# A change to a kernel

A Trainium2 kernel in raw Bass. Each change is traced through the code before it is run; then its result is given, and at the end why.

## The inputs

From the reference program:

~~~python
D_MODEL = 1024
BATCH = 1
SEQ = 1024
DEPTH = 1
DEC_BATCH = 8
DEC_SEQ = 1
PAST_LEN = 2048
PAGE_SIZE = 128
HEAD_DIM = 64
N_HEADS = D_MODEL // HEAD_DIM
N_KV_HEADS = 4
GROUP = N_HEADS // N_KV_HEADS
D_ATTN = N_HEADS * HEAD_DIM
D_KV = N_KV_HEADS * HEAD_DIM
D_RNN = D_MODEL
RNN_BLOCKS = 16
RNN_BLOCK = D_RNN // RNN_BLOCKS
RNN_CONV = 4
RG_C = 8.0
D_FF = ((8 * D_MODEL // 3 + 127) // 128) * 128
FFN_CONV = 3
META_TOKENS = 16
BLOCK = 128
EPS = 1e-6
SB_SCALE = 1.0 / math.sqrt(HEAD_DIM)
SB_BIAS_INIT = -8.0
D_IN = D_ATTN + 2 * D_KV + 2 * D_RNN + 2 * D_MODEL
SPLITS = (D_ATTN, D_ATTN + D_KV, D_ATTN + 2 * D_KV, D_ATTN + 2 * D_KV + D_RNN,
          D_ATTN + 2 * D_KV + 2 * D_RNN)
kernel_name = 'hybrid_stickbreak_rglru_convffn_step'
~~~

The reference program's inputs, by name, type and shape:

~~~text
x_prompt: float32 [1, 1024, 1024]
x_sample: float32 [8, 1, 1024]
cache_k: float32 [1, 160, 128, 4, 64]
cache_v: float32 [1, 160, 128, 4, 64]
page_table: int32 [8, 16]
state_rnn_h: float32 [1, 8, 1024]
state_rnn_conv: float32 [1, 8, 3, 1024]
state_ffn_conv: float32 [1, 8, 2, 5632]
meta_tokens: float32 [16, 1024]
g_mix: float32 [1, 1024]
w_in: float32 [1, 1024, 5632]
sb_bias: float32 [1, 16]
w_rnn_conv: float32 [1, 4, 1024]
b_rnn_conv: float32 [1, 1024]
w_rgate: float32 [1, 16, 64, 64]
b_rgate: float32 [1, 1024]
w_igate: float32 [1, 16, 64, 64]
b_igate: float32 [1, 1024]
rglru_lambda: float32 [1, 1024]
w_out: float32 [1, 1024, 1024]
g_ffn: float32 [1, 1024]
w_up: float32 [1, 1024, 5632]
w_ffn_conv: float32 [1, 3, 5632]
b_ffn_conv: float32 [1, 5632]
w_down: float32 [1, 2816, 1024]
g_final: float32 [1024]
~~~

## The kernel

This version passes the check below. Parts that the changes do not touch are left out, as marked.

~~~python
import concourse.bass as bass
from concourse import mybir
from contextlib import ExitStack
F32, F32R, BF16, I32 = mybir.dt.float32, mybir.dt.float32r, mybir.dt.bfloat16, mybir.dt.int32
ALU, ACT = mybir.AluOpType, mybir.ActivationFunctionType
P = 128
D = 1024
KT = D // P
SEQ, META, DEC = 1024, 16, 8
HD, HEADS, KVH = 64, 16, 4
PROMPT = META + SEQ
FIRST = DEC
LAST = DEC + PROMPT
COLS = 1050
CHUNKS = 3
CW = COLS // CHUNKS
TILES = 9
HEAD_ROWS = DEC + META
K_COL, V_COL, XR_COL, GR_COL, GA_COL, GB_COL = 1024, 1280, 1536, 2560, 3584, 4608
DFF = 2816
FT = DFF // P
EPS = 1e-6
PAGES, PAGE, N_PHYS = 16, 128, 160
R_CONVSTATE, R_H0, R_CONVW, R_CONVB, R_BR, R_BI, R_LAM, R_GMIX, R_GFFN, N_ROWS = 0, 24, 32, 36, 37, 38, 39, 40, 41, 42
F_STATE, F_W, F_B, F_ROWS = 0, 16, 19, 20
def token_tile(t):
    return (0, HEAD_ROWS) if t == 0 else (HEAD_ROWS + P * (t - 1), P)
def tiles_for_chunk(c):
    return next(t + 1 for t in range(TILES) if t == TILES - 1 or sum(token_tile(t)) >= CW * (c + 1))
def nth(turn, per_turn, index, credit=0):
    return turn * per_turn + (index + 1 + credit)
class Chain:
    def __init__(self, eng, sem):
        self.eng, self.sem, self.base, self.n = eng, sem, 0, 0
    def turn(self, base, i, per_turn):
        self.base, self.n = base + i * per_turn, 0
    def mark(self, ins):
        ins.then_inc(self.sem, 1)
        self.n += 1
    def step(self, ins):
        self.mark(ins)
        self.eng.wait_ge(self.sem, self.base + self.n)
def project(pe, out, w_hi, w_lo, x_hi, x_lo, col):
    return project_part(pe, out, w_hi, w_lo, x_hi, x_lo, col, 0, KT)
def project_part(pe, out, w_hi, w_lo, x_hi, x_lo, col, k0, k1):
    last = None
    for k in range(k0, k1):
        for w, x in ((w_hi, x_hi), (w_hi, x_lo), (w_lo, x_hi)):
            last = pe.matmul(out, w[:, k, :], x[:, k, col:col + CW],
                             start=(k == 0 and w is w_hi and x is x_hi), stop=(k == KT - 1 and w is w_lo))
    return last
def phase_qkv(nc, g, sem):
    ctx = ExitStack()
    with ctx:
        sb = lambda name, shape, dt=F32: ctx.enter_context(nc.sbuf_tensor(name, shape, dt))
        pb = lambda name, shape: ctx.enter_context(nc.psum_tensor(name, shape, F32))
# ... lines 57 to 106 left out
        with nc.Block() as block:
            @block.sync
            def _(sp):
                def load_w(slot, index, col):
                    sp.wait_ge(w_lo_ready, index)
                    sp.dma_start(w_raw[:, slot, :, :], w_view[:, :, bass.ds(col, P)]).then_inc(w_in[slot], 16)
                sp.sem_inc(q_stored[0], 32)
                sp.sem_inc(q_stored[1], 32)
                for r, n, src in ((R_CONVSTATE, 24, g.state_rnn_conv.rearrange("o s j d -> (o s j) d")),
                                  (R_H0, 8, g.state_rnn_h[0]), (R_CONVW, 4, g.w_rnn_conv[0]),
# ... lines 117 to 134 left out
                with sp.Fori(0, KT // 2, 1) as i:
                    for s in range(2):
                        load_w(s, nth(i, 2, s) + 2, i * (2 * P) + (2 + s) * P)
                        sp.wait_ge(q_cols, nth(i, 2, s))
                        for h in range(2):
                            sp.dma_start(g.q_scr[bass.ds(i * 4 + 2 * s + h, 1), 0:HD, :].rearrange("a p c -> p (a c)"),
                                         q_stage[HD * h:HD * (h + 1), s, FIRST:LAST]).then_inc(q_stored[s], 16)
                for n in (10, 11):
                    load_w(n % 2, n + 1, P * n)
                for j in range(2):
                    sp.wait_ge(proj_out, 2 + CHUNKS * (KT + j + 1))
                    for h in range(2):
                        sp.dma_start(g.k_scr[2 * j + h, :, :],
                                     kv_ch[HD * h:HD * (h + 1), j, FIRST:LAST]).then_inc(k_stored, 16)
                for t in range(TILES):
                    sp.wait_ge(kv_out, t + 1)
# ... lines 151 to 172 left out
            def _(pool):
                pool.sem_inc(w_lo_ready, 2)
                pool.memset(g.ident[:, :], 0.0).then_inc(consts, 1)
                pool.memset(g.tri[:, :], 1.0).then_inc(consts, 1)
# ... lines 177 to 188 left out
                def low_part(slot, index):
                    pool.wait_ge(w_hi_ready, index)
                    pool.tensor_tensor(w_lo[:, slot, :, :], w_raw[:, slot, :, :],
                                       w_hi[:, slot, :, :].bitcast(F32), ALU.subtract).then_inc(w_lo_ready, 1)
# ... lines 193 to 196 left out
            def _(act):
                own = Chain(act, act_step)
                act.sem_inc(proj_out, 2)
                def square(t):
                    _, nr = token_tile(t)
                    act.wait_ge(x_in[t], 32 if t == 0 else 16)
                    if t >= 2:
                        act.wait_ge(squared, t - 1)
                    act.activation(junk[0:nr, t % 2, :], x_tok[0:nr, t, :], ACT.Square,
                                   accum_out=stat[0:nr, 0, t:t + 1]).then_inc(squared, 1)
                def high_part(slot, chunks, turn):
                    act.wait_ge(w_in[slot], turn)
                    act.wait_ge(proj_done, chunks)
                    act.activation(w_hi[:, slot, :, :], w_raw[:, slot, :, :], ACT.Copy).then_inc(w_hi_ready, 1)
# ... lines 211 to 225 left out
                def evacuate(bank, index, out, scale):
                    act.wait_ge(proj_done, index + 6)
                    act.activation(out, proj[:, bank, 0:CW], ACT.Copy, scale=scale).then_inc(proj_out, 1)
# ... lines 229 to 306 left out
            def _(pe):
                pe.sem_inc(proj_done, 6)
                pe.wait_ge(consts, 3)
                pe.wait_ge(rows_in, 16 * 9)
# ... lines 311 to 325 left out
                def tile(slot, index, first_chunk, base):
                    pe.wait_ge(w_lo_ready, index + 2)
                    for c in range(CHUNKS):
                        n = first_chunk + c
                        pe.wait_ge(proj_out, base + n + 1)
                        last = project(pe, proj[:, n % 2, 0:CW], w_hi[:, slot], w_lo[:, slot],
                                       g.n_hi, g.n_lo, CW * c)
                        last.then_inc(proj_done, 1)
# ... lines 334 to 345 left out
BLOCK_ORDER = (8, 0, 7, 1, 6, 2, 5, 3, 4)
UNITS = tuple((a, b) for a in range(2) for b in BLOCK_ORDER)
SLOTS = len(UNITS)
Z_AT = (0, 1040, 1056, 0, 144, 928, 1200, 0, 400, 928, 0, 16, 928, 1072, 0, 272, 1040, 1440)
Z_RING = 1968
Z_BANK_AT = {0: 1040, 1: 1024, 2: 1024, 3: 1024}
LAG = 2
SUMS_RING = 2096
def unit(s):
    a, b = UNITS[s]
    return (a, b, 0, META, META) if b == 0 else (a, b, META + P * (b - 1), P, META + P * b)
def key_groups(b):
    blocks = [(m, META + P * (m - 1), P) for m in range(1, b + 1)] + [(0, 0, META)]
    return [blocks[n:n + 4] for n in range(0, len(blocks), 4)]
GROUPS_TO = [0]
for _, _b in UNITS:
    GROUPS_TO.append(GROUPS_TO[-1] + len(key_groups(_b)))
GROUPS = GROUPS_TO[-1]
CHUNK_ORDER = [(w, c) for w in ("xr", "ga", "gr") for c in range(CHUNKS)] + \
    [("rg", 0), ("gb", 0), ("ig", 0), ("rg", 1), ("gb", 1), ("ig", 1), ("rg", 2), ("gb", 2), ("ig", 2)]
STEPS_EARLY = (8, 8, 6, 6, 6, 6, 6, 6, 6, 6, 4, 4)
PLACES = []
# ... lines 368 to 377 left out
def chunks_of(s):
    return [n for place in PLACES[s] for n, _, k1 in place if k1 == KT]
def keys_of(s):
    return unit(s)[4] if 0 <= s < SLOTS else 0
def soft_at(s):
    return 0 if s % 2 == 0 else SUMS_RING - keys_of(s)
def pos_at(s):
    at = keys_of(s) if s % 2 == 0 else keys_of(s + 1)
    assert at + keys_of(s) <= (SUMS_RING - keys_of(s + 1) if s % 2 == 0 else soft_at(s))
    return at
def score_banks(s):
    at = Z_BANK_AT.get(unit(s)[1], 0)
    return set(range(at // 512, (at + keys_of(s) - 1) // 512 + 1))
def phase_mix(nc, g, sem):
    ctx = ExitStack()
    with ctx:
        sb = lambda name, shape, dt=F32: ctx.enter_context(nc.sbuf_tensor(name, shape, dt))
        pb = lambda name, shape: ctx.enter_context(nc.psum_tensor(name, shape, F32))
        w_raw = sb("b_w_raw", [P, 2, KT, P])
        w_hi = sb("b_w_hi", [P, 2, KT, P], F32R)
        w_lo = sb("b_w_lo", [P, 2, KT, P], F32R)
        q_in = sb("b_q_in", [HD + 1, 2, PROMPT])
        k_in = sb("b_k_in", [HD + 1, PROMPT])
        v_in = sb("b_v_in", [P, TILES, HD])
        z = sb("b_z", [P, Z_RING])
        sums = sb("b_sums", [P, SUMS_RING])
        never = sb("b_never", [P, P], BF16)
        ident_b = sb("b_ident_b", [P, P], BF16)
        w_t = sb("b_w_t", [P, 2, 4, P])
        xr = sb("b_xr", [P, COLS])
        xc = sb("b_xc", [P, COLS])
        gr = sb("b_gr", [P, COLS])
        gb = sb("b_gb", [P, COLS])
        rg = sb("b_rg", [P, COLS])
        ig = sb("b_ig", [P, COLS])
        gate_w = sb("b_gate_w", [P, 2, P])
        pc = sb("b_pc", [P, N_ROWS])
        rc = sb("b_rc", [P, 4])
        page = sb("b_page", [P, 2, 2, KVH * HD])
        k_t = sb("b_k_t", [P, 4, P])
        zd = sb("b_zd", [P, HEADS, PAGES])
        softd = sb("b_softd", [P, HEADS, PAGES])
        posd = sb("b_posd", [P, HEADS, PAGES])
        spd = sb("b_spd", [P, HEADS, PAGES + 1])
        laterd = sb("b_laterd", [P, HEADS, PAGES + 1])
        vacc = sb("b_vacc", [P, 2, 8])
        p_proj = pb("b_p_proj", [P, 2, 512])
        p_z = pb("b_p_z", [P, 3 * 512])
        p_wt = pb("b_p_wt", [P, 4, P])
        p_av = pb("b_p_av", [P, 512])
        p_kt = pb("b_p_kt", [P, 512])
        p_zd = p_av[:, 256:512].rearrange("p (h n) -> p h n", n=PAGES)
        p_td = p_kt[:, 0:256].rearrange("p (h n) -> p h n", n=PAGES)
        p_vd = p_kt[:, 0:16].rearrange("p (a h) -> p a h", a=2)
        w_in = [sem(f"b_w_in{s}") for s in range(2)]
        q_arr = [sem(f"b_q_arr{s}") for s in range(2)]
        k_arr, v_arr, gw_arr = sem("b_k_arr"), sem("b_v_arr"), sem("b_gw_arr")
        page_arr = [sem(f"b_page_arr{s}") for s in range(2)]
        page_used = sem("b_page_used")
        inits = sem("b_inits")
        w_hi_ready = sem("b_w_hi_ready")
        w_lo_ready = sem("b_w_lo_ready")
        proj_done = sem("b_proj_done")
        proj_out = sem("b_proj_out")
        qk_done = sem("b_qk_done")
        z_copied = sem("b_z_copied")
        pos_done = sem("b_pos_done")
        soft_done = sem("b_soft_done")
        summed = sem("b_summed")
        arg_ready = sem("b_arg_ready")
        w_ready = sem("b_w_ready")
        wt_turned = sem("b_wt_turned")
        wt_out = sem("b_wt_out")
        av_group = sem("b_av_group")
        av_out = sem("b_av_out")
        kt_out = sem("b_kt_out")
        zd_done = sem("b_zd_done")
        zd_read = sem("b_zd_read")
        posd_done = sem("b_posd_done")
        softd_done = sem("b_softd_done")
        laterd_done = sem("b_laterd_done")
        td_done = sem("b_td_done")
        argd_ready = sem("b_argd_ready")
        wd_ready = sem("b_wd_ready")
        vd_added = sem("b_vd_added")
        att_out = sem("b_att_out")
        xc_ready = sem("b_xc_ready")
        tail_done = sem("b_tail_done")
        tail_act = sem("b_tail_act")
        act_step = sem("b_act_step")
        dve_step = sem("b_dve_step")
        gated = sem("b_gated")
        root_used = sem("b_root_used")
        masks = sem("b_masks")
        passed = sem("b_passed")
        w_view = g.w_in.rearrange("o (k p) c -> p (o k) c", p=P)
        T_GR, T_GA, T_GB, T_R, T_I, T_Y, T_SQRT, T_LN, T_A, T_RS, TAIL = range(11)
        with nc.Block() as block:
            @block.sync
            def _(sp):
                def load_w(slot, index, col):
                    sp.wait_ge(w_lo_ready, index)
                    sp.dma_start(w_raw[:, slot, :, :], w_view[:, :, bass.ds(col, P)]).then_inc(w_in[slot], 16)
                def load_pages(i, j):
                    cache = g.cache_k if j < 8 else g.cache_v
                    numbers = [sp.value_load(g.table[0:1, bass.ds(i * PAGES + (2 * (j % 8) + n), 1)],
                                             min_val=0, max_val=N_PHYS - 1) for n in range(2)]
                    sp.wait_ge(page_used, nth(i, 16, j))
                    for n in range(2):
                        src = cache[0].rearrange("n t h d -> n t (h d)")[bass.ds(numbers[n], 1), :, :]
                        sp.dma_start(page[:, j % 2, n, :], src.rearrange("a t c -> (a t) c"))\
                          .then_inc(page_arr[j % 2], 16)
                def load_q(i, a):
                    sp.wait_ge(qk_done, nth(i, SLOTS, 9 * a + 8))
                    sp.dma_start(q_in[:, a, :], g.q_scr[bass.ds(i * 2 + a, 1), :, :]
                                 .rearrange("a p c -> p (a c)")).then_inc(q_arr[a], 16)
                load_w(0, 1, XR_COL)
                sp.wait_ge(inits, 7)
                with sp.Fori(0, KT, 1) as i:
                    group = i // 2
                    load_q(i, 0)
                    load_pages(i, 0)
                    load_q(i, 1)
                    sp.dma_start(k_in[0:HD, :], g.k_scr[bass.ds(group, 1), :, :]
                                 .rearrange("a p c -> p (a c)")).then_inc(k_arr, 16)
                    load_w(1, nth(i, 4, 1), i * P + GA_COL)
                    sp.wait_ge(av_group, nth(i, GROUPS, GROUPS - 1))
                    sp.dma_start(v_in[0:META, 0, :], g.v_scr[0:META, bass.ds(group * HD, HD)]).then_inc(v_arr, 16)
                    sp.dma_start(v_in[:, 1:TILES, :], g.v_scr[META:PROMPT, bass.ds(group * HD, HD)]
                                 .rearrange("(t p) d -> p t d", p=P)).then_inc(v_arr, 16)
                    load_pages(i, 1)
                    sp.wait_ge(proj_done, nth(i, SLOTS, SLOTS - 1))
                    for n, w in ((0, g.w_rgate), (1, g.w_igate)):
                        for h in range(2):
                            sp.dma_start(gate_w[HD * h:HD * (h + 1), n, HD * h:HD * (h + 1)],
                                         w[0, bass.ds(i * 2 + h, 1), :, :].rearrange("a p c -> p (a c)"))\
                              .then_inc(gw_arr, 16)
                    load_w(0, nth(i, 4, 2), i * P + GR_COL)
                    for j in range(2, 16):
                        load_pages(i, j)
                        if j == 2:
                            load_w(1, nth(i, 4, 3), i * P + GB_COL)
                        if j == 6:
                            load_w(0, nth(i, 4, 4), i * P + (XR_COL + P))
            @block.gpsimd
            def _(pool):
                pool.sem_inc(w_lo_ready, 2)
                for n, (part, value) in enumerate(((z[:, 0:P], 0.0), (gate_w[:, :, :], 0.0), (k_in[HD:HD + 1, :], 1.0),
                                                   (xc[:, LAST:COLS], 0.0), (zd[:, :, :], 0.0),
                                                   (spd[:, :, PAGES:PAGES + 1], 0.0))):
                    if n:
                        pool.wait_ge(inits, n)
                    pool.memset(part, value).then_inc(inits, 1)
                pool.affine_select(out=z[:, 0:P], in_=z[:, 0:P], compare_op=ALU.is_gt, fill=-1e30, base=0,
                                   pattern=[[-1, P]], channel_multiplier=1).then_inc(inits, 1)
                def low_part(slot, index):
                    pool.wait_ge(w_hi_ready, index)
                    pool.tensor_tensor(w_lo[:, slot, :, :], w_raw[:, slot, :, :],
                                       w_hi[:, slot, :, :].bitcast(F32), ALU.subtract).then_inc(w_lo_ready, 1)
                low_part(0, 1)
                with pool.Fori(0, KT, 1) as i:
                    for t in range(4):
                        low_part((t + 1) % 2, nth(i, 4, t + 1))
            @block.scalar
            def _(act):
                own = Chain(act, act_step)
                act.sem_inc(proj_out, 2)
                def high_part(slot, chunks, turns):
                    act.wait_ge(w_in[slot], turns)
                    act.wait_ge(proj_done, chunks)
                    act.activation(w_hi[:, slot, :, :], w_raw[:, slot, :, :], ACT.Copy).then_inc(w_hi_ready, 1)
                def tail_step(i, out, in_, func, after=None, **kw):
                    if after is not None:
                        act.wait_ge(tail_act, nth(i, TAIL, after))
                    act.activation(out, in_, func, **kw).then_inc(tail_act, 1)
                def gates(i):
                    ga = g.mix[:, bass.ds(i + 1, 1), :].rearrange("p a c -> p (a c)")
                    act.wait_ge(proj_out, nth(i, SLOTS, SLOTS - 2, 2))
                    tail_step(i, gr[:, :], gr[:, :], ACT.Gelu_apprx_tanh)
                    tail_step(i, ga, ga, ACT.Tanh, scale=0.5)
                    tail_step(i, gb[:, :], gb[:, :], ACT.Tanh, scale=0.5)
                    tail_step(i, rg[:, :], rg[:, :], ACT.Tanh, bias=rc[:, 2:3], scale=0.5)
                def tail(i):
                    act.wait_ge(proj_out, nth(i, SLOTS, SLOTS - 1, 2))
                    tail_step(i, ig[:, :], ig[:, :], ACT.Tanh, bias=rc[:, 3:4], scale=0.5)
                    act.wait_ge(gated, nth(i, 1, 0))
                    tail_step(i, gr[:, :], rg[:, :], ACT.Tanh, T_R, bias=rc[:, 1:2], scale=rc[:, 1:2])
                    tail_step(i, xr[:, :], gr[:, :], ACT.Sqrt, T_Y, scale=2.0)
                    act.preload_act_table_set("natural_log_exp_and_others")
                    tail_step(i, gr[:, :], gr[:, :], ACT.Ln, T_SQRT, bias=1.0)
                def late_tail(i, s):
                    if s == 0:
                        tail_step(i, rg[:, :], rg[:, :], ACT.Exp, bias=rc[:, 0:1], scale=rc[:, 0:1])
                    if s == 1:
                        tail_step(i, gr[:, :], gr[:, :], ACT.Exp, T_LN, scale=-0.5)
# ... lines 573 to 577 left out
                def slots(i, first):
                    own.turn(0, i, 2 * SLOTS + 2)
                    for s in range(SLOTS + LAG):
                        if s in (1, 4, 8, 12):
                            t = s // 4
                            high_part((t + 1) % 2, nth(i, SLOTS, SLOTS - 1) if t == 0
                                      else nth(i, SLOTS, 3 * t - 1, SLOTS), 16 * (nth(i, 2, (0, 1, 1, 2)[t])))
                        if s < SLOTS:
                            a, b, q0, nq, nk = unit(s)
                            zs, so = z[0:nq, Z_AT[s]:Z_AT[s] + nk], sums[0:nq, soft_at(s):soft_at(s) + nk]
                            act.wait_ge(z_copied, nth(i, SLOTS, s, 2))
                            act.wait_ge(summed, nth(i, SLOTS, s))
                            own.step(act.activation(so, zs, ACT.Abs))
                            own.step(act.activation(so, so, ACT.Exp, scale=-1.0))
                            act.activation(so, so, ACT.Ln, bias=1.0).then_inc(soft_done, 1)
                        if 1 <= s <= SLOTS:
                            a, b, q0, nq, nk = unit(s - 1)
                            zs = z[0:nq, Z_AT[s - 1]:Z_AT[s - 1] + nk]
                            act.wait_ge(arg_ready, nth(i, SLOTS, s - 1, 1))
                            act.activation(zs, zs, ACT.Exp).then_inc(w_ready, 1)
                        if s == SLOTS + 1:
                            gates(i)
                        for n in chunks_of(s):
                            what, c = CHUNK_ORDER[n]
                            cols = slice(CW * c, CW * (c + 1))
                            if what == "ga":
                                out = g.mix[:, bass.ds(i + 1, 1), cols].rearrange("p a c -> p (a c)")
                            else:
                                out = {"xr": xr, "gr": gr, "gb": gb, "rg": rg, "ig": ig}[what][:, cols]
                            if n == 0 and not first:
                                act.wait_ge(root_used, nth(i, 1, 0) - 1)
                            if n == 6 and not first:
                                act.wait_ge(tail_done, nth(i, 1, 0) - 1)
                            act.wait_ge(proj_done, nth(i, SLOTS, n, SLOTS))
                            act.activation(out, p_proj[:, n % 2, 0:CW], ACT.Copy).then_inc(proj_out, 1)
                        if not first:
                            late_tail(i - 1, s)
                        if s == 8:
                            act.wait_ge(zd_read, nth(i, 1, 0))
                            own.step(act.activation(softd[:, :, :], zd[:, :, :], ACT.Abs))
                            own.step(act.activation(softd[:, :, :], softd[:, :, :], ACT.Exp, scale=-1.0))
                            act.activation(softd[:, :, :], softd[:, :, :], ACT.Ln, bias=1.0).then_inc(softd_done, 1)
                        if s == 11:
                            act.wait_ge(argd_ready, nth(i, 1, 0))
                            act.activation(zd[:, :, :], zd[:, :, :], ACT.Exp).then_inc(wd_ready, 1)
                    assert own.n == 2 * SLOTS + 2
                    tail(i)
                slots(0, True)
                with act.Fori(1, KT, 1) as i:
                    slots(i, False)
                for s in range(2):
                    late_tail(KT - 1, s)
            @block.vector
            def _(dve):
                own = Chain(dve, dve_step)
                for s, n in ((z_copied, 2), (summed, 2), (arg_ready, 1), (wt_out, 1), (av_out, 1),
                             (vd_added, 1)):
                    dve.sem_inc(s, n)
                dve.wait_ge(inits, 7)
                dve.wait_ge(masks, 2)
                def turn_out(i, s, n):
                    a, b, q0, nq, nk = unit(s)
                    q = GROUPS_TO[s] + n
                    blocks = key_groups(b)[n]
                    full = [m for m, _, size in blocks if size == P]
                    dve.wait_ge(wt_turned, nth(i, GROUPS, q, GROUPS))
                    dve.wait_ge(av_group, nth(i, GROUPS, q - 2, GROUPS))
                    if full and len(blocks) > len(full):
                        dve.tensor_copy(w_t[:, q % 2, 0:len(full), 0:nq], p_wt[:, 0:len(full), 0:nq])
                    if len(blocks) > len(full):
                        r = len(full)
                        dve.tensor_copy(w_t[0:META, q % 2, r, 0:nq], p_wt[0:META, r, 0:nq]).then_inc(wt_out, 1)
                    else:
                        dve.tensor_copy(w_t[:, q % 2, 0:len(full), 0:nq], p_wt[:, 0:len(full), 0:nq])\
                           .then_inc(wt_out, 1)
                def values_out(i, s):
                    a, b, q0, nq, nk = unit(s)
                    dve.wait_ge(av_group, nth(i, GROUPS, GROUPS_TO[s + 1] - 1, GROUPS))
                    rows = slice(HD * a, HD * (a + 1))
                    dve.tensor_copy(g.mix[rows, bass.ds(i, 1), FIRST + q0:FIRST + q0 + nq]
                                    .rearrange("p a c -> p (a c)"),
                                    p_av[rows, P * (s % 2):P * (s % 2) + nq]).then_inc(av_out, 1)
                def conv(i, s):
                    cw = lambda j: pc[:, R_CONVW + j:R_CONVW + j + 1]
                    cb = pc[:, R_CONVB:R_CONVB + 1]
                    if s == 4:
                        own.mark(dve.tensor_copy(pc[:, :], g.par[:, bass.ds(i, 1), :].rearrange("p a r -> p (a r)")))
                        own.mark(dve.tensor_copy(rc[:, :], g.rates[:, :, bass.ds(i, 1)].rearrange("p r a -> p (r a)")))
                        dve.wait_ge(proj_out, nth(i, SLOTS, 2, 2))
                        own.mark(dve.tensor_copy(g.x_out[:, bass.ds(i, 1), 0:DEC].rearrange("p a c -> p (a c)"),
                                                 xr[:, 0:DEC]))
                        own.step(dve.tensor_copy(g.x_out[:, bass.ds(i, 1), DEC:DEC + 3].rearrange("p a c -> p (a c)"),
                                                 xr[:, LAST - 3:LAST]))
                        own.step(dve.tensor_scalar(xc[:, 0:DEC], xr[:, 0:DEC], cw(3), cb, ALU.mult, ALU.add))
                        for j in range(3):
                            own.step(dve.scalar_tensor_tensor(xc[:, 0:DEC], pc[:, R_CONVSTATE + j:R_CONVSTATE + 24:3],
                                                              cw(j), xc[:, 0:DEC], ALU.mult, ALU.add))
                    if s == 5:
                        own.step(dve.memset(xr[:, FIRST - 3:FIRST], 0.0))
                        own.step(dve.tensor_scalar(xc[:, FIRST:LAST], xr[:, FIRST:LAST], cw(3), cb,
                                                   ALU.mult, ALU.add))
                    if s in (7, 8, 10):
                        j = {7: 2, 8: 1, 10: 0}[s]
                        ins = dve.scalar_tensor_tensor(xc[:, FIRST:LAST], xr[:, FIRST - 3 + j:LAST - 3 + j], cw(j),
                                                       xc[:, FIRST:LAST], ALU.mult, ALU.add)
                        if j:
                            own.step(ins)
                        else:
                            ins.then_inc(xc_ready, 1)
                CONV_STEPS = 8 + 2 + 2
                def decode(i, s):
                    if s < 8:
                        dve.wait_ge(page_used, nth(i, 16, s, 2))
                        if s:
                            dve.wait_ge(zd_done, nth(i, 8, s - 1))
                        dve.tensor_copy(k_t[:, :, :].rearrange("p a c -> p (a c)"), p_kt[:, :]).then_inc(kt_out, 1)
                    if s == 8:
                        dve.wait_ge(zd_done, nth(i, 8, 7))
                        dve.tensor_tensor(zd[:, :, :], p_zd,
                                          g.bias_all[:, :].unsqueeze(2).to_broadcast([P, HEADS, PAGES]),
                                          ALU.add).then_inc(zd_read, 1)
                        dve.wait_ge(zd_read, nth(i, 1, 0))
                        dve.tensor_scalar(posd[:, :, :], zd[:, :, :], 0.0, None, ALU.max).then_inc(posd_done, 1)
                        dve.wait_ge(posd_done, nth(i, 2, 0))
                    if s == 9:
                        dve.wait_ge(softd_done, nth(i, 1, 0))
                        dve.tensor_tensor(spd[:, :, 0:PAGES], softd[:, :, :], posd[:, :, :],
                                          ALU.add).then_inc(posd_done, 1)
                        dve.wait_ge(posd_done, nth(i, 2, 1))
                        flat = lambda x: x[:, :, :].rearrange("p h n -> p (h n)")
                        n = HEADS * (PAGES + 1)
                        dve.tensor_tensor_scan(flat(laterd)[:, 0:n - 1][:, ::-1],
                                               flat(g.page_mask)[:, 0:n - 1][:, ::-1],
                                               flat(spd)[:, 1:n][:, ::-1], 0.0,
                                               ALU.mult, ALU.add).then_inc(laterd_done, 1)
                    if s == 10:
                        dve.wait_ge(td_done, nth(i, 1, 0))
                        dve.tensor_tensor(zd[:, :, :], zd[:, :, :], p_td, ALU.subtract).then_inc(argd_ready, 1)
                    if s >= 12:
                        dve.wait_ge(page_used, nth(i, 16, s - 4, 2))
                        if s == 12:
                            dve.tensor_copy(vacc[:, :, :], p_vd).then_inc(vd_added, 1)
                        else:
                            dve.tensor_tensor(vacc[:, :, :], vacc[:, :, :], p_vd, ALU.add).then_inc(vd_added, 1)
                        dve.wait_ge(vd_added, nth(i, 8, s - 12, 1))
                def decode_values_out(i):
                    for pair in range(2):
                        for half in range(2):
                            for odd in range(2):
                                t0 = 4 * pair + 2 * half
                                last = dve.tensor_copy(g.att_dec[HD * odd:HD * (odd + 1), t0:t0 + 2, bass.ds(i, 1)],
                                                vacc[HD * half:HD * (half + 1), pair,
                                                     4 * half + odd:4 * half + odd + 3:2].unsqueeze(2))
                    last.then_inc(att_out, 1)
                    dve.wait_ge(att_out, nth(i, 1, 0))
                def tail(i):
                    dve.wait_ge(tail_act, nth(i, TAIL, T_GB))
                    dve.scalar_tensor_tensor(gb[:, :], gb[:, :], 1.0, gr[:, :], ALU.add, ALU.mult).then_inc(gated, 1)
                def late_tail(i, s):
                    here = g.mix[:, bass.ds(i, 1), :].rearrange("p a c -> p (a c)")
                    ga = g.mix[:, bass.ds(i + 1, 1), :].rearrange("p a c -> p (a c)")
                    if s == 0:
                        dve.wait_ge(tail_act, nth(i, TAIL, T_I))
                        own.step(dve.scalar_tensor_tensor(ig[:, :], ig[:, :], 1.0, xc[:, :], ALU.add, ALU.mult))
                        dve.wait_ge(tail_act, nth(i, TAIL, T_SQRT))
                        dve.scalar_tensor_tensor(ig[:, :], ig[:, :], 0.5, xr[:, :], ALU.mult, ALU.mult)\
                           .then_inc(root_used, 1)
                        dve.wait_ge(av_out, nth(i, SLOTS, SLOTS - 1, 1))
                        own.mark(dve.tensor_scalar(g.gate_dec[:, bass.ds(i, 1), :].rearrange("p a c -> p (a c)"),
                                                   ga[:, 0:DEC], 1.0, None, ALU.add))
                    if s == 1:
                        own.mark(dve.scalar_tensor_tensor(here[:, FIRST:LAST], ga[:, FIRST:LAST], 1.0,
                                                          here[:, FIRST:LAST], ALU.add, ALU.mult))
                        dve.wait_ge(root_used, nth(i, 1, 0))
                        dve.wait_ge(tail_act, nth(i, TAIL, T_RS))
                        own.step(dve.tensor_tensor(ig[:, :], ig[:, :], gr[:, :], ALU.mult))
                    if s == 3:
                        own.mark(dve.tensor_tensor_scan(ig[:, FIRST:LAST], rg[:, FIRST:LAST], ig[:, FIRST:LAST], 0.0,
                                                        ALU.mult, ALU.add))
                        own.step(dve.tensor_tensor(rg[:, 0:DEC], rg[:, 0:DEC], pc[:, R_H0:R_H0 + DEC], ALU.mult))
                        own.step(dve.tensor_tensor(ig[:, 0:DEC], ig[:, 0:DEC], rg[:, 0:DEC], ALU.add))
                        own.mark(dve.tensor_copy(g.h_out[:, bass.ds(i, 1), 0:DEC].rearrange("p a c -> p (a c)"),
                                                 ig[:, 0:DEC]))
                        own.step(dve.tensor_copy(g.h_out[:, bass.ds(i, 1), DEC:DEC + 1].rearrange("p a c -> p (a c)"),
# ... lines 762 to 765 left out
                    if s == 5:
                        dve.tensor_tensor(here[:, FIRST:LAST], gb[:, FIRST:LAST], here[:, FIRST:LAST],
                                          ALU.add).then_inc(tail_done, 1)
                TAIL_STEPS, LATE_STEPS = 0, 11
# ... lines 770 to 786 left out
                            dve.tensor_copy(zs, p_z[0:nq, zp:zp + nk]).then_inc(z_copied, 1)
                        if 1 <= s <= SLOTS:
                            u = s - 1
                            a, b, q0, nq, nk = unit(u)
                            zs = z[0:nq, Z_AT[u]:Z_AT[u] + nk]
                            so = sums[0:nq, soft_at(u):soft_at(u) + nk]
                            pos = sums[0:nq, pos_at(u):pos_at(u) + nk]
                            dve.wait_ge(z_copied, nth(i, SLOTS, u, 2))
                            dve.wait_ge(arg_ready, nth(i, SLOTS, u))
                            dve.tensor_scalar(pos, zs, 0.0, None, ALU.max).then_inc(pos_done, 1)
                            dve.wait_ge(pos_done, nth(i, SLOTS, u))
                            dve.wait_ge(soft_done, nth(i, SLOTS, u))
                            dve.tensor_tensor_scan(pos[:, ::-1], so[:, ::-1], pos[:, ::-1], 0.0, ALU.add, ALU.add)\
                               .then_inc(summed, 1)
                        if groups > 1:
                            turn_out(i, v, 1)
                        if 1 <= s <= SLOTS:
                            dve.wait_ge(summed, nth(i, SLOTS, u, 2))
                            dve.tensor_tensor(zs, zs, pos, ALU.subtract).then_inc(arg_ready, 1)
                        if groups > 2:
                            turn_out(i, v, 2)
                        if groups:
                            values_out(i, v)
                        decode(i, s)
                        if not first:
                            late_tail(i - 1, s)
                        conv(i, s)
                    tail(i)
                    assert own.n == CONV_STEPS + TAIL_STEPS + (0 if first else LATE_STEPS), own.n
                    decode_values_out(i)
                slots(0, True)
                with dve.Fori(1, KT, 1) as i:
                    slots(i, False)
                own.turn(KT * (CONV_STEPS + TAIL_STEPS + LATE_STEPS) - LATE_STEPS, 0, 0)
                for s in (0, 1, 3, 4, 5):
                    late_tail(KT - 1, s)
                dve.wait_ge(tail_done, KT)
                own.step(dve.tensor_tensor(g.gate_dec[:, :, :], g.gate_dec[:, :, :], g.att_dec[:, :, :],
                                           ALU.mult))
                own.step(dve.tensor_tensor(g.mix[:, 0:KT, 0:DEC], g.mix[:, 0:KT, 0:DEC], g.gate_dec[:, :, :],
                                           ALU.add))
            @block.tensor
            def _(pe):
                for s, n in ((proj_done, SLOTS), (qk_done, SLOTS), (wt_turned, GROUPS), (av_group, GROUPS),
                             (page_used, 2)):
                    pe.sem_inc(s, n)
                pe.wait_ge(masks, 2)
                def scores(i, s):
                    a, b, q0, nq, nk = unit(s)
                    zp = Z_BANK_AT.get(b, 0)
                    if s == 0:
                        pe.wait_ge(k_arr, 16 * nth(i, 1, 0))
                    if s % 9 == 0:
                        pe.wait_ge(q_arr[a], 16 * nth(i, 1, 0))
                    alone = s == 0 or score_banks(s) & score_banks(s - 1)
                    pe.wait_ge(z_copied, nth(i, SLOTS, s + 1 if alone else s))
                    diagonal = zp + nk - nq
                    c = zp
                    while c < zp + nk:
                        e = min(zp + nk, (c // 512 + 1) * 512)
                        m = max(c, diagonal)
                        last = pe.matmul(p_z[0:nq, c:e], q_in[:, a, q0:q0 + nq], k_in[:, c - zp:e - zp],
                                         start=True, stop=m >= e)
                        if m < e:
                            last = pe.matmul(p_z[0:nq, m:e], ident_b[0:nq, 0:nq],
                                             never[0:nq, m - diagonal:e - diagonal], start=False, stop=True)
                        c = e
                    last.then_inc(qk_done, 1)
                def turn(i, s, n):
                    a, b, q0, nq, nk = unit(s)
                    q = GROUPS_TO[s] + n
                    if n == 0:
                        pe.wait_ge(w_ready, nth(i, SLOTS, s))
                    pe.wait_ge(wt_out, nth(i, GROUPS, q))
                    if b == 0:
                        pe.sem_inc(passed, 1)
                    for r, (m, k0, size) in enumerate(key_groups(b)[n]):
                        last = pe.transpose(p_wt[0:size, r, 0:nq], z[0:nq, Z_AT[s] + k0:Z_AT[s] + k0 + size],
                                            g.ident[0:nq, 0:nq])
                    last.then_inc(wt_turned, 1)
                def values(i, s, n):
                    a, b, q0, nq, nk = unit(s)
                    q = GROUPS_TO[s] + n
                    groups = key_groups(b)
                    if s == 0 and n == 0:
                        pe.wait_ge(v_arr, 32 * nth(i, 1, 0))
                    if n == 0:
                        pe.wait_ge(av_out, nth(i, SLOTS, s))
                    if n == 0 and s == 9 - LAG:
                        pe.wait_ge(zd_read, nth(i, 1, 0))
                    pe.wait_ge(wt_out, nth(i, GROUPS, q, 1))
                    for r, (m, k0, size) in enumerate(groups[n]):
                        last = pe.matmul(p_av[HD * a:HD * (a + 1), P * (s % 2):P * (s % 2) + nq],
                                         v_in[0:size, m, :], w_t[0:size, q % 2, r, 0:nq],
                                         start=(n == 0 and r == 0), stop=(m == 0))
                    last.then_inc(av_group, 1)
                def decode(i, s):
                    if 1 <= s <= 8:
                        j = s - 1
                        pe.wait_ge(kt_out, nth(i, 8, j))
                        if s > LAG:
                            pe.wait_ge(av_out, nth(i, SLOTS, s - LAG))
                        for n in range(2):
                            for pair in range(2):
                                last = pe.matmul(p_zd[:, 8 * pair:8 * (pair + 1), 2 * j + n], k_t[:, 2 * n + pair, :],
                                                 g.q_block[:, pair, bass.ds(i, 1), :].rearrange("p a h -> p (a h)"),
                                                 start=True, stop=True)
                        last.then_inc(zd_done, 1)
                    if s < 8:
                        pe.wait_ge(page_arr[s % 2], 32 * nth(i, 8, s // 2))
                        if s == 0:
                            pe.wait_ge(vd_added, nth(i, 8, -1, 1))
                        for n in range(2):
                            for pair in range(2):
                                r = 2 * n + pair
                                last = pe.transpose(p_kt[:, P * r:P * (r + 1)],
                                                    page[:, s % 2, n, P * pair:P * (pair + 1)], g.ident[:, :])
                        last.then_inc(page_used, 1)
                    if s == 10:
                        pe.wait_ge(laterd_done, nth(i, 1, 0))
                        pe.matmul(p_td, g.tri[:, :], spd[:, :, 0:PAGES], start=True, stop=False)
                        pe.matmul(p_td, g.ones[:, :], laterd[:, :, 0:PAGES], start=False, stop=True)\
                          .then_inc(td_done, 1)
                    if s >= 12:
                        j = s - 12
                        if j == 0:
                            pe.wait_ge(wd_ready, nth(i, 1, 0))
                        else:
                            pe.wait_ge(vd_added, nth(i, 8, j - 1, 1))
                        pe.wait_ge(page_arr[j % 2], 32 * nth(i, 8, 4 + j // 2))
                        for pair in range(2):
                            for n in range(2):
                                last = pe.matmul(p_vd[:, pair, :], page[:, j % 2, n, P * pair:P * (pair + 1)],
                                                 zd[:, 8 * pair:8 * (pair + 1), 2 * j + n], start=(n == 0),
                                                 stop=(n == 1))
                        last.then_inc(page_used, 1)
                def project_piece(i, n, k0, k1):
                    what, c = CHUNK_ORDER[n]
                    if k0 == 0:
                        pe.wait_ge(proj_out, nth(i, SLOTS, n))
                    if what in ("rg", "ig"):
                        if n == 9:
                            pe.wait_ge(xc_ready, nth(i, 1, 0))
                            pe.wait_ge(gw_arr, 64 * nth(i, 1, 0))
                        last = pe.matmul(p_proj[:, n % 2, 0:CW], gate_w[:, 0 if what == "rg" else 1, :],
                                         xc[:, CW * c:CW * (c + 1)], start=True, stop=True)
                    else:
                        tile = ("xr", "ga", "gr", "gb").index(what)
                        if k0 == 0 and c == 0:
                            pe.wait_ge(w_lo_ready, nth(i, 4, tile, 2))
                        last = project_part(pe, p_proj[:, n % 2, 0:CW], w_hi[:, tile % 2], w_lo[:, tile % 2],
# ... lines 938 to 959 left out
def phase_out(nc, g, sem):
    ctx = ExitStack()
    with ctx:
        sb = lambda name, shape, dt=F32: ctx.enter_context(nc.sbuf_tensor(name, shape, dt))
        pb = lambda name, shape: ctx.enter_context(nc.psum_tensor(name, shape, F32))
# ... lines 965 to 984 left out
        def rows_of(t):
            return g.x1_scr[0:HEAD_ROWS, :] if t == 0 else g.x1_scr[HEAD_ROWS + P * (t - 1):HEAD_ROWS + P * t, :]
# ... lines 987 to 989 left out
                def load_x(t):
                    if t >= 2:
                        sp.wait_ge(stored[t % 2], 16 * (t // 2))
                        sp.wait_ge(normed, t - 1)
                    if t == 0:
                        sp.dma_start(x1[0:DEC, 0, :], g.x_sample.rearrange("s o d -> (s o) d")).then_inc(x_arr[0], 16)
                        sp.dma_start(x1[DEC:HEAD_ROWS, 0, :], g.meta_tokens).then_inc(x_arr[0], 16)
                    else:
                        sp.dma_start(x1[:, t % 2, :], g.x_prompt[0, P * (t - 1):P * t, :]).then_inc(x_arr[t % 2], 16)
# ... lines 999 to 1014 left out
            def _(pool):
                for k in range(KT):
                    pool.wait_ge(wo_hi_ready, k + 1)
                    pool.tensor_tensor(wo_lo[:, k, :], wo_raw[:, k % 2, :], wo_hi[:, k, :].bitcast(F32),
                                       ALU.subtract).then_inc(wo_lo_ready, 1)
# ... lines 1020 to 1094 left out
FPAIR = 2
TURNS = FT // FPAIR
UPC = 2 * FPAIR * CHUNKS
DOWNC = KT * CHUNKS
def phase_ffn(nc, g, sem):
    ctx = ExitStack()
    with ctx:
        sb = lambda name, shape, dt=F32: ctx.enter_context(nc.sbuf_tensor(name, shape, dt))
        pb = lambda name, shape: ctx.enter_context(nc.psum_tensor(name, shape, F32))
# ... lines 1104 to 1137 left out
        def up_col(i, u):
            return i * (FPAIR * P) + (P * (u // 2) + (DFF if u % 2 else 0))
        with nc.Block() as block:
            @block.sync
            def _(sp):
                def load_up(slot, index, i, u):
                    sp.wait_ge(lo_ready, index)
                    sp.dma_start(w_raw[:, slot, :, :], up_view[:, :, bass.ds(up_col(i, u), P)]).then_inc(w_arr[slot], 16)
                def load_down(slot, index, i, n):
                    sp.wait_ge(lo_ready, index)
                    sp.dma_start(w_raw[:, slot, :, :].rearrange("p k c -> p (k c)"),
                                 g.w_down[0, bass.ds(i * (FPAIR * P) + P * n, P), :]).then_inc(w_arr[slot], 16)
# ... lines 1150 to 1168 left out
            def _(pool):
                pool.sem_inc(lo_ready, 2)
                pool.memset(y[:, 0:KT, :], 0.0).then_inc(inits, 1)
                def low_up(slot, index, raw):
                    pool.wait_ge(hi_up, index)
                    pool.tensor_tensor(w_lo[:, slot, :, :], w_raw[:, raw, :, :],
                                       w_hi[:, slot, :, :].bitcast(F32), ALU.subtract).then_inc(lo_ready, 1)
                def low_down(n, index, raw):
                    pool.wait_ge(hi_down, index)
                    pool.tensor_tensor(wd_lo[:, n, :], w_raw[:, raw, :, :].rearrange("p k c -> p (k c)"),
                                       wd_hi[:, n, :].bitcast(F32), ALU.subtract).then_inc(lo_ready, 1)
# ... lines 1180 to 1190 left out
            def _(act):
                act.sem_inc(up_out, 2)
                def high_up(slot, chunks, raw, turns):
                    act.wait_ge(w_arr[raw], turns)
                    act.wait_ge(up_done, chunks)
                    act.activation(w_hi[:, slot, :, :], w_raw[:, raw, :, :], ACT.Copy).then_inc(hi_up, 1)
                def high_down(n, chunks, raw, turns):
                    act.wait_ge(w_arr[raw], turns)
                    act.wait_ge(down_done, chunks)
                    act.activation(wd_hi[:, n, :], w_raw[:, raw, :, :].rearrange("p k c -> p (k c)"),
                                   ACT.Copy).then_inc(hi_down, 1)
                def up_tile(i, u):
                    act.wait_ge(conv_done, nth(i, 4, u))
                    for c in range(CHUNKS):
                        n = CHUNKS * u + c
                        act.wait_ge(up_done, nth(i, UPC, n, 6))
                        act.activation(up[:, u % 2, CW * c:CW * (c + 1)], p_up[:, n % 2, 0:CW],
                                       ACT.Copy).then_inc(up_out, 1)
                def gelu(i, n):
                    act.wait_ge(conv_done, nth(i, 4, 2 * n, 2))
                    act.activation(cv[:, 0, 0:LAST], cv[:, 0, 0:LAST], ACT.Gelu_apprx_tanh).then_inc(gelu_done, 1)
                def high_a(i):
                    for n in range(FPAIR):
                        act.wait_ge(prod_done, nth(i, FPAIR, n))
                        act.activation(a_hi[:, n, 0:LAST], prod[:, n, 0:LAST], ACT.Copy).then_inc(a_hi_ready, 1)
# ... lines 1216 to 1249 left out
            def _(dve):
                own = Chain(dve, dve_step)
                for s, n in ((conv_done, 2), (down_out, 4), (prod_done, 2)):
                    dve.sem_inc(s, n)
                CONV = 7
                def conv(i, u):
# ... lines 1256 to 1266 left out
                    for j in range(2):
                        own.step(dve.scalar_tensor_tensor(c[:, 0:DEC], fp[:, F_STATE + j:F_STATE + 16:2], cw(j),
                                                          c[:, 0:DEC], ALU.mult, ALU.add))
                    own.step(dve.memset(x[:, FIRST - 2:FIRST], 0.0))
                    own.step(dve.tensor_scalar(c[:, FIRST:LAST], x[:, FIRST:LAST], cw(2), cb, ALU.mult, ALU.add))
                    own.step(dve.scalar_tensor_tensor(c[:, FIRST:LAST], x[:, FIRST - 1:LAST - 1], cw(1),
                                                      c[:, FIRST:LAST], ALU.mult, ALU.add))
                    dve.scalar_tensor_tensor(c[:, FIRST:LAST], x[:, FIRST - 2:LAST - 2], cw(0),
                                             c[:, FIRST:LAST], ALU.mult, ALU.add).then_inc(conv_done, 1)
                def gated(i, n):
                    dve.wait_ge(gelu_done, nth(i, FPAIR, n))
                    dve.wait_ge(conv_done, nth(i, 4, 2 * n + 1, 2))
                    dve.tensor_tensor(prod[:, n, 0:LAST], cv[:, 0, 0:LAST], cv[:, 1, 0:LAST],
                                      ALU.mult).then_inc(prod_done, 1)
                    dve.wait_ge(prod_done, nth(i, FPAIR, n, 2))
                def low_a(m):
                    for n in range(FPAIR):
                        dve.wait_ge(a_hi_ready, nth(m, FPAIR, n))
                        dve.tensor_tensor(a_lo[:, n, 0:LAST], prod[:, n, 0:LAST], a_hi[:, n, 0:LAST].bitcast(F32),
                                          ALU.subtract).then_inc(a_lo_ready, 1)
                    dve.wait_ge(a_lo_ready, nth(m, FPAIR, 1, 1))
                def add_down(m):
                    for n in range(DOWNC):
                        tile, c = n // CHUNKS, n % CHUNKS
                        to = y[:, tile, CW * c:CW * (c + 1)]
                        dve.wait_ge(down_done, nth(m, DOWNC, n, DOWNC))
                        dve.tensor_tensor(to, to, p_down[:, n % 4, 0:CW], ALU.add).then_inc(down_out, 1)
# ... lines 1294 to 1317 left out
            def _(pe):
                for s, n in ((up_done, 6), (down_done, DOWNC)):
                    pe.sem_inc(s, n)
                pe.wait_ge(par_arr, 16 * 18)
                for half in range(2):
# ... lines 1323 to 1328 left out
                def up_tiles(i, split):
                    for u in range(4):
                        pe.wait_ge(lo_ready, split(u))
                        for c in range(CHUNKS):
                            n = CHUNKS * u + c
                            pe.wait_ge(up_out, nth(i, UPC, n))
                            project(pe, p_up[:, n % 2, 0:CW], w_hi[:, u % 2], w_lo[:, u % 2],
                                    g.n_hi, g.n_lo, CW * c).then_inc(up_done, 1)
# ... lines 1337 to 1354 left out
def phase_last(nc, g, sem):
    ctx = ExitStack()
    with ctx:
        sb = lambda name, shape, dt=F32: ctx.enter_context(nc.sbuf_tensor(name, shape, dt))
        pb = lambda name, shape: ctx.enter_context(nc.psum_tensor(name, shape, F32))
# ... lines 1360 to 1404 left out
                def rows(n):
                    src, t, to = kept[n]
                    act.wait_ge(rows_turned, n + 1)
                    act.activation(to[:, P * t:P * (t + 4)], p_rows[0:to.shape[0], n % 4, :],
                                   ACT.Copy).then_inc(rows_out, 1)
# ... lines 1410 to 1462 left out
    def __init__(self, ins, outs):
        (self.x_prompt, self.x_sample, self.cache_k, self.cache_v, self.page_table, self.state_rnn_h,
         self.state_rnn_conv, self.state_ffn_conv, self.meta_tokens, self.g_mix, self.w_in, self.sb_bias,
         self.w_rnn_conv, self.b_rnn_conv, self.w_rgate, self.b_rgate, self.w_igate, self.b_igate,
         self.rglru_lambda, self.w_out, self.g_ffn, self.w_up, self.w_ffn_conv, self.b_ffn_conv,
         self.w_down, self.g_final) = (ins[name] for name in _INS)
        (self.y_prompt, self.y_sample, self.prompt_k, self.prompt_v, self.prompt_rnn_h, self.prompt_rnn_conv,
         self.prompt_ffn_conv, self.sample_k, self.sample_v, self.sample_rnn_h, self.sample_rnn_conv,
         self.sample_ffn_conv) = (outs[name] for name, _ in _OUTS)
def hybrid_step(nc, a, o):
    ctx = ExitStack()
    with ctx:
        sb = lambda name, shape, dt=F32: ctx.enter_context(nc.sbuf_tensor(name, shape, dt))
        sem = lambda name: ctx.enter_context(nc.semaphore(name))
# ... lines 1477 to 1494 left out
        g.q_scr = nc.dram_tensor("q_scr", (HEADS, HD + 1, PROMPT), F32).ap()
        g.k_scr = nc.dram_tensor("k_scr", (KVH, HD, PROMPT), F32).ap()
        g.x1_scr = nc.dram_tensor("x1_scr", (HEAD_ROWS + SEQ, D), F32).ap()
        g.v_scr = nc.dram_tensor("v_scr", (PROMPT, KVH * HD), F32).ap()
# ... lines 1499 to 1504 left out
_INS = ['x_prompt', 'x_sample', 'cache_k', 'cache_v', 'page_table', 'state_rnn_h', 'state_rnn_conv',
# ... lines 1506 to 1508 left out
_OUTS = [('y_prompt', (1, SEQ, D)), ('y_sample', (DEC, 1, D)),
# ... lines 1510 to 1514 left out
def kernel(**inputs):
# ... lines 1516 to 1520 left out
    for name in _INS:
        x = np.ascontiguousarray(inputs[name])
        arrays[f"in_{name}"] = x
        ins[name] = nc.dram_tensor(f"in_{name}", x.shape, mybir.dt.from_np(x.dtype), kind="ExternalInput").ap()
    for name, shape in _OUTS:
        outs[name] = nc.dram_tensor(f"out_{name}", shape, F32, kind="ExternalOutput").ap()
# ... lines 1527 to 1530 left out
~~~

## The check

Each version is built for the chip and then run in the instruction-level simulator with its race detector on. The run must end, and the outputs must be finite and agree with the reference within bounds. A version can fail by a data race, a semaphore race, a deadlock, NaN or inf, wrong values, a read of memory that it has not written, or a refusal by the build. The simulator fills memory that was never written with NaN and refuses most reads of bytes that still belong to an earlier tile. The race detector takes semaphore waits and drains, with what follows from them, as order. Queue order serves between TensorE's matmuls and transposes, except in the row-tile case below; on another engine it does not order a compute instruction's write after an earlier compute instruction's read, whatever the distance. It also counts as data races, when nothing orders them, two engines on one PSUM bank and 32-partition quadrant, reads included; two matmuls from different row tiles of one tiling mode into one bank and quadrant; and two Pool instructions in which different Q7 cores both read or both write the same 16 partitions, the cores being counted from each operand's start partition. A wait on an engine's compute instruction covers its earlier compute instructions. Most reads of SBUF or PSUM bytes last written under another tensor's name are refused, padding included.

## Change 1, to the kernel above

~~~diff
--- before.py
+++ after.py
@@ -664,6 +664,7 @@
                         own.mark(dve.tensor_copy(pc[:, :], g.par[:, bass.ds(i, 1), :].rearrange("p a r -> p (a r)")))
                         own.mark(dve.tensor_copy(rc[:, :], g.rates[:, :, bass.ds(i, 1)].rearrange("p r a -> p (r a)")))
                         dve.wait_ge(proj_out, nth(i, SLOTS, 2, 2))
+                        own.mark(dve.memset(xr[:, FIRST - 3:FIRST], 0.0))
                         own.mark(dve.tensor_copy(g.x_out[:, bass.ds(i, 1), 0:DEC].rearrange("p a c -> p (a c)"),
                                                  xr[:, 0:DEC]))
                         own.step(dve.tensor_copy(g.x_out[:, bass.ds(i, 1), DEC:DEC + 3].rearrange("p a c -> p (a c)"),
@@ -673,7 +674,6 @@
                             own.step(dve.scalar_tensor_tensor(xc[:, 0:DEC], pc[:, R_CONVSTATE + j:R_CONVSTATE + 24:3],
                                                               cw(j), xc[:, 0:DEC], ALU.mult, ALU.add))
                     if s == 5:
-                        own.step(dve.memset(xr[:, FIRST - 3:FIRST], 0.0))
                         own.step(dve.tensor_scalar(xc[:, FIRST:LAST], xr[:, FIRST:LAST], cw(3), cb,
                                                    ALU.mult, ALU.add))
                     if s in (7, 8, 10):
~~~

### Trace

1. The diff, in order.
 - Hunk 1, `conv`, `s == 4`: adds `own.mark(dve.memset(xr[:, FIRST - 3:FIRST], 0.0))` after the `proj_out` wait and before the first `x_out` copy. It touches SBUF `xr` columns 5:8 (FIRST = 8) and semaphore `dve_step`.
 - Hunk 2, `conv`, `s == 5`: removes the same memset, which was a `step` (increment plus wait) ahead of the `tensor_scalar` on `xc[:, FIRST:LAST]`.

2. Step count. The assert wants `CONV_STEPS` = 8 + 2 + 2 = 12 in the first turn. At s = 4 the old body has marks pc, rc, x_out and steps x_out tail, tensor_scalar and three taps: 8. The new body has 9. At s = 5 the count falls from 2 to 1, and s = 7 and 8 give one each. 9 + 1 + 2 = 12. The assert holds, and so does the per-turn base for later turns. No deadlock follows from counting.

3. Is the memset ordered behind the Scalar engine's writes of `xr`? The line is `dve.wait_ge(proj_out, nth(i, SLOTS, 2, 2))`. For i = 0 it is 0 + 3 + 2 = 5: the 2 of `act.sem_inc(proj_out, 2)` plus the evacuations of chunks 0, 1, 2, all `("xr", c)`. For i = 3 it is 59 and for i = 7 it is 131. Columns 5:8 lie in chunk 0 (columns 0:350). The write follows the evacuation, so this closes at the wait.

4. Do older readers of `xr` still run? In turn i - 1 the last reader is the `ig` product with `xr[:, :]` that increments `root_used`. The Vector engine waits `root_used` at `late_tail` s = 1, earlier in its queue than `conv` s = 4. The Scalar engine also waits `root_used` before chunk 0. Closed by those waits.

5. What follows the memset on the Vector queue? For i = 0, `own.base + own.n` starts at 0:
 - pc copy, mark: 1
 - rc copy, mark: 2
 - memset of `xr[:, 5:8]`, mark: 3
 - `tensor_copy(g.x_out[..., 0:DEC], xr[:, 0:DEC])`, mark: 4
 - `tensor_copy(g.x_out[..., DEC:DEC + 3], xr[:, LAST - 3:LAST])`, step: 5, then a wait for 5.
 `mark` is only `ins.then_inc(self.sem, 1)` and `self.n += 1`; it emits no `wait_ge`. The memset writes columns 5, 6, 7, and the next instruction reads columns 0 to 7. Is any wait between them? None: the first wait on `dve_step` comes after the second copy. The `proj_out` wait stands before the memset and says nothing about it.

6. Could queue order cover that pair? The race detector takes semaphore waits and drains as order, and serves queue order only between TensorE instructions. The Trainium skill's VectorE page likewise says that the drain after each op does not make a same-engine read-after-write safe, and that a wait or an intervening op is needed. Nothing intervenes here. The write of `xr[:, 5:8]` and the read of `xr[:, 0:8]` are unordered on every schedule and in all eight turns. This is a data race. The second copy reads columns 1045:1048 and has no overlap.

7. What would the values be, apart from the race? Columns 0:8 of `xr` are the eight decode rows' projections, one per sequence. If the memset lands first, `x_out` columns 5:8 become 0 for decode sequences 5 to 7. The later `tensor_scalar(xc[:, 0:DEC], xr[:, 0:DEC], cw(3), cb, ...)` is behind the step's wait for 5, so it surely reads zeros there: the decode convolution loses its current-token term for three of eight sequences. The recurrence for those samples then uses a wrong `xc`, and the gates `rg` and `ig` are also computed from it. In the old order the zeroing at s = 5 came after both uses. So wrong values are certain as well.

8. The remaining consumers of the zeros: at s = 5 the `tensor_scalar` reads `xr[:, 8:1048]`, which does not touch 5:8. The taps at s = 7, 8 and 10 read from columns 7, 6 and 5. They come after several `step` waits that cover the memset. No fault. The removed wait at s = 5 ordered nothing else: the last tap of s = 4 was a `step` with its own wait. The `xc` ranges 0:8 and 8:1048 are disjoint.

9. Build legality: a float32 memset of three SBUF columns is the same operand form as before. Nothing to refuse.

10. Weighing. Two faults are certain: the unordered memset and copy on `xr[:, 5:8]` at s = 4 of the first turn, and the zeroed decode inputs of sequences 5 to 7. The race is met in the run at that first pair, before any output can be compared. The forecast is a data race, with wrong values as the second fault behind it.

Verdict before the run: it fails with a data race (chance of passing: 2 in 100).

### Result

The version failed with a data race.

~~~text
RaceCondition: Single-core race (core 0)
READ(b_xr) without proper synchronization with prior op WRITE(b_xr) which is DVE instruction #134, but this READ is only synchronized with DVE instructions through #128.
Prior Instruction I-2449 : DVE Memset wait:S[b_proj_out]>=5 out=[dt.float32@b_xr_set+5:[[1050, 128], [1, 3]]] mode=Const constant=0  update:S[b_dve_step]++1
Current Instruction I-2450 : DVE TensorCopy out=[dt.float32@x_out_set:[[88, 128], [1, 8]]] in=[dt.float32@b_xr_set:[[1050, 128], [1, 8]]]  update:S[b_dve_step]++1
~~~

## Trying a fix

Steps 5 to 7 found this fault: I-2449 is the marked memset of `xr` columns 5:8, I-2450 the unwaited `x_out` copy of columns 0:8. A repair must zero after both decode readers; behind the `tensor_scalar` step, still at `s == 4`, also preserves sequences 5 to 7.

~~~diff
--- before.py
+++ after.py
@@ -665,5 +665,4 @@
                         own.mark(dve.tensor_copy(rc[:, :], g.rates[:, :, bass.ds(i, 1)].rearrange("p r a -> p (r a)")))
                         dve.wait_ge(proj_out, nth(i, SLOTS, 2, 2))
-                        own.mark(dve.memset(xr[:, FIRST - 3:FIRST], 0.0))
                         own.mark(dve.tensor_copy(g.x_out[:, bass.ds(i, 1), 0:DEC].rearrange("p a c -> p (a c)"),
                                                  xr[:, 0:DEC]))
@@ -671,4 +670,5 @@
                                                  xr[:, LAST - 3:LAST]))
                         own.step(dve.tensor_scalar(xc[:, 0:DEC], xr[:, 0:DEC], cw(3), cb, ALU.mult, ALU.add))
+                        own.mark(dve.memset(xr[:, FIRST - 3:FIRST], 0.0))
                         for j in range(3):
                             own.step(dve.scalar_tensor_tensor(xc[:, 0:DEC], pc[:, R_CONVSTATE + j:R_CONVSTATE + 24:3],
~~~

The step after `tensor_scalar` waits for both decode readers of `xr` before the memset overwrites columns 5:8. The memset is the sixth increment at `s == 4`; the tap that follows touches only `xc` and `pc`, and its wait for seven covers the memset long before the prompt taps read columns 7, 6 and 5. The count stays 9 + 1 + 2 = 12, so the assert and later bases hold. No new ordering risk is apparent, and the decode values return to those of the passing kernel. Chance of passing: 97 in 100.

The patched version passed the check.

The pass confirms the new place for the memset, still at `s == 4`, and the count of 12 in the first turn; the patched version was not run on a chip. The patch cures the fault, adds no wait, and gives up only the place ahead of the decode readers. The forecast's "its wait for seven" is the first turn's number; in later turns the turn's base and `late_tail` have raised it. No other printed place shows the slip.

## Why change 1 failed

The deciding rule is the stated check, which takes queue order only between TensorE instructions; a `mark` on the Vector queue therefore orders nothing before the next instruction. Before the change, the `step` on the second `x_out` copy and the `step` on the decode `tensor_scalar` stood between those readers and the zeroing.

A chip would be harmed. The Trainium skill's VectorE page says a same-engine read-after-write is unsafe without a wait or an intervening op. A bare wait after the early memset would still leave zeros for the decode `tensor_scalar`.

The trace in hindsight. The forecast was right, by the right cause. Steps 5 and 6 decided it. Recounted: 9 + 1 + 2 = 12 steps; `proj_out` thresholds 5, 59 and 131; taps starting at columns 7, 6 and 5. The first result settles the pair and that the `proj_out` wait does not order it. The second fault, zeroed decode inputs in step 7, was never seen in a run; the patched version does not have it, since the zeroing follows both uses. Parts of `slots` and `late_tail` are left out, so the turn bases in step 2 and the full list of older `xr` readers in step 4 rest on the printed parts only.

To carry over. When a write moves earlier on the Vector queue, list every reader of those columns between its new and old place: check for a wait after the write, and then whether those readers needed the old contents.
